# A change to a kernel

A Trainium2 kernel in Tile. Each change is traced through the code before it is run; then its result is given, and at the end why.

## The inputs

From the reference program:

~~~python
D_MODEL = 1024
BATCH = 1
SEQ = 1024
DEPTH = 1
N_META = 16
GRID_W = 64
EXPAND = 2
D_MIX = EXPAND * D_MODEL
GLA_WIDTH = D_MIX // 2
GLA_HEADS = 4
GLA_DV = GLA_WIDTH // GLA_HEADS
GLA_DK = GLA_DV // 2
GLA_KEY_WIDTH = GLA_HEADS * GLA_DK
GLA_GATE_RANK = 16
GLA_TAU = 16.0
GLA_CHUNK = 64
NA_WIDTH = D_MIX - GLA_WIDTH
NA_HEAD_DIM = 64
NA_HEADS = NA_WIDTH // NA_HEAD_DIM
NA_WIN_H_MAX = 8
NA_WIN_W = 16
RMS_EPS = 1e-6
IN_SPLIT_WIDTHS = (GLA_KEY_WIDTH, GLA_KEY_WIDTH, GLA_WIDTH, GLA_GATE_RANK, GLA_GATE_RANK, GLA_WIDTH,
                   NA_WIDTH, NA_WIDTH, NA_WIDTH, NA_WIDTH)
D_IN_PROJ = sum(IN_SPLIT_WIDTHS)
kernel_name = "hybrid_gla_natten_meta_encoder"
_drawn_inputs = setup_inputs
def setup_inputs(seed: int = 0) -> dict:
    key = jax.random.key(seed)
    ks = jax.random.split(key, 16)
    f32 = jnp.float32
    nrm = lambda k, s, sc: jax.random.normal(k, s, f32) * sc
    return {
        "x": nrm(ks[0], (BATCH, SEQ, D_MODEL), 1.0),
        "meta_tokens": nrm(ks[1], (N_META, D_MODEL), 1.0),
        "norm_g": 1.0 + nrm(ks[2], (DEPTH, D_MODEL), 0.02),
        "w_in": nrm(ks[3], (DEPTH, D_MODEL, D_IN_PROJ), D_MODEL ** -0.5),
        "w_decay_fwd": nrm(ks[4], (DEPTH, GLA_GATE_RANK, GLA_KEY_WIDTH), GLA_GATE_RANK ** -0.5),
        "b_decay_fwd": nrm(ks[5], (DEPTH, GLA_KEY_WIDTH), 0.1),
        "w_decay_bwd": nrm(ks[6], (DEPTH, GLA_GATE_RANK, GLA_KEY_WIDTH), GLA_GATE_RANK ** -0.5),
        "b_decay_bwd": nrm(ks[7], (DEPTH, GLA_KEY_WIDTH), 0.1),
        "gla_out_norm_g": 1.0 + nrm(ks[8], (DEPTH, GLA_DV), 0.02),
        "q_norm_g": 1.0 + nrm(ks[9], (DEPTH, NA_HEAD_DIM), 0.02),
        "k_norm_g": 1.0 + nrm(ks[10], (DEPTH, NA_HEAD_DIM), 0.02),
        "rpb": nrm(ks[11], (DEPTH, NA_HEADS, 2 * NA_WIN_H_MAX - 1, 2 * NA_WIN_W - 1), 0.02),
        "meta_bias": nrm(ks[12], (DEPTH, NA_HEADS, N_META), 0.02),
        "w_out": nrm(ks[13], (DEPTH, D_MIX, D_MODEL), D_MIX ** -0.5),
    }
def setup_inputs(seed=0):
    import zlib
    import numpy as np
    out = dict(_drawn_inputs(seed))
    spreads = {}
    factors = {'norm_g': 3.417,
     'b_decay_fwd': 4.758,
     'b_decay_bwd': 4.898,
     'gla_out_norm_g': 7.612,
     'q_norm_g': 8.0,
     'k_norm_g': 8.0,
     'rpb': 8.0,
     'meta_bias': 8.0}
    for name, (base, spread) in spreads.items():
        noise = np.random.default_rng([zlib.crc32(name.encode()), seed]).standard_normal(out[name].shape)
        drawn = base * np.exp(spread * noise) if base else spread * noise
        out[name] = __import__('jax').numpy.asarray(drawn.astype(out[name].dtype))
    for name, factor in factors.items():
        out[name] = (out[name] * factor).astype(out[name].dtype)
    return out
~~~

## The kernel

This version passes the check below. Parts that the changes do not touch are left out, as marked.

~~~python
import heapq
from contextlib import ExitStack
import concourse.bass as bass
import concourse.tile as tile
from concourse import mybir
from concourse._compat import with_exitstack
F32 = mybir.dt.float32
F32R = mybir.dt.float32r
U32 = mybir.dt.uint32
AF = mybir.ActivationFunctionType
OP = mybir.AluOpType
AX = mybir.AxisListType
PSUM = bass.MemoryType.PSUM
DRAM = bass.MemoryType.DRAM
EPS = 1e-6
BIG = 1.0e30
NKB = 8
NPAIR = 8
BLK = 132
MSLOT = 32
START_BLOCK = (0, 1, 3, 5)
NW = 9
class Sched:
    def __init__(self):
        self.pe = 0.0
        self.heap = []
        self.n = 0
        self.filler = None
        self.done = set()
        self.fill = 0.0
    def defer(self, ns, fn):
        state = []
        def once():
            if not state:
                state.append(1)
                fn()
        self.n += 1
        heapq.heappush(self.heap, (self.pe + ns, self.n, once))
        return once
    def adv(self, ns):
        self.pe += ns
        while self.heap and self.heap[0][0] <= self.pe:
            heapq.heappop(self.heap)[2]()
    def flush(self):
        while self.heap:
            heapq.heappop(self.heap)[2]()
    def step_filler(self):
        if self.filler is None:
            return False
        try:
            c = next(self.filler)
        except StopIteration:
            self.filler = None
            return False
        self.adv(c)
        self.fill += c
        return True
    def until(self, key):
        while key not in self.done:
            if not self.step_filler():
                self.flush()
                assert key in self.done, key
# ... lines 63 to 102 left out
):
    nc = tc.nc
    pe, dve, act, pool, sp = nc.tensor, nc.vector, nc.scalar, nc.gpsimd, nc.sync
    S = Sched()
    ctx.enter_context(tc.manual_schedule())
    def f32(ap):
        return ap.bitcast(F32)
    psum = ctx.enter_context(tc.tile_pool(name="psum", bufs=2, space=PSUM))
    dram = ctx.enter_context(tc.tile_pool(name="dram", bufs=1, space=DRAM))
    con = ctx.enter_context(tc.tile_pool(name="con", bufs=1))
    wp = ctx.enter_context(tc.tile_pool(name="wp", bufs=NW))
    shr = ctx.enter_context(tc.tile_pool(name="shr", bufs=4))
    upool_cm = tc.tile_pool(name="upool", bufs=1, side="right")
    upool = upool_cm.__enter__()
    o_scr = dram.tile([16, 128, 1024], F32, name="o_scr")
    v_scr = dram.tile([4, 1024, 256], F32, name="v_scr")
    def ps_tile(tag, name, bufs):
        return psum.tile([128, 512], F32, tag=tag, name=name, bufs=bufs)
    ident = con.tile([128, 128], F32, name="ident")
    epsm = con.tile([128, 8], F32, name="epsm")
    pool.memset(epsm, -0.5)
    gk_t = con.tile([128, 1], F32, name="gk_t")
    qkg_t = con.tile([128, 2], F32, name="qkg_t")
    def rstd(dst, ss, inv_n, eng_n):
        pool.tensor_scalar(dst, ss, inv_n, EPS, OP.mult, OP.add)
        pool.tensor_tensor(dst, dst, epsm[: dst.shape[0], :eng_n], OP.pow)
    pieces = []
    def add_block(key, aps, pack=1):
        pieces.extend((key, i, pack, a) for i, a in enumerate(aps))
# ... lines 132 to 144 left out
    NRAW = 5
    def piece_dma(j):
        if j < len(pieces):
            a = pieces[j][3]
            t = wp.tile([128, 512], F32, tag="raw", name=f"raw{j}", bufs=NRAW)
            sp.dma_start(t[:, : a.shape[1]], a)
            raw[j] = t
    def piece_split(j):
        if j < len(pieces):
            key, i, pack, a = pieces[j]
            n = a.shape[1]
            wh = wp.tile([128, 512], F32R, tag="wh", name=f"wh{j}")
            wl = wp.tile([128, 512], F32R, tag="wl", name=f"wl{j}")
# ... lines 158 to 169 left out
    def pump():
        piece_split(nsplit[0])
        nsplit[0] += 1
    uh = upool.tile([128, NKB, 1024], F32R, name="uh")
    ul = upool.tile([128, NKB, 1024], F32R, name="ul")
    um = upool.tile([128, NKB, 48], F32R, name="um")
    def zt_tile(name, pool_=None):
        if pool_ is not None:
            return pool_.tile([128, 1024], F32, tag="zt2", name=name, bufs=2)
        return shr.tile([128, 1024], F32, tag="zt", name=name, bufs=3)
    gbc = zt_tile("gbc")
    xt = {}
    def x_load(b, q):
        t = zt_tile(f"x{b}")
        if b == 8:
            q.dma_start(t[:16], meta)
        else:
            q.dma_start(t, xp[b])
        xt[b] = t
# ... lines 189 to 191 left out
    for j in range(NRAW):
        piece_dma(j)
    act.dma_start(ident, c_ident)
    act.dma_start(qkg_t, qkg)
    dve.tensor_tensor(gk_t, qkg_t[:, 0:1], qkg_t[:, 1:2], OP.mult)
    dve.tensor_scalar(gk_t, gk_t, 0.125, None, OP.mult)
    pool.memset(f32(um[:, :, 16:32]), 0.0)
    def u_vec(b):
        n = 16 if b == 8 else 128
        t = xt[b]
        j0 = ps_tile("ps", f"j0_{b}", 2)
        j1 = ps_tile("ps", f"j1_{b}", 2)
        st = shr.tile([128, 4], F32, tag="ust", name=f"ust{b}", bufs=2)
        act.activation(j0[:n], t[:n, :512], AF.Square, accum_out=st[:n, 0:1])
        act.activation(j1[:n], t[:n, 512:], AF.Square, accum_out=st[:n, 1:2])
        dve.tensor_tensor(st[:n, 2:3], st[:n, 0:1], st[:n, 1:2], OP.add)
        rstd(st[:n, 3:4], st[:n, 2:3], 1.0 / 1024, 1)
        dve.scalar_tensor_tensor(t[:n], t[:n], st[:n, 3:4], gbc[:n], OP.mult, OP.mult)
    def u_pe(b):
        n = 16 if b == 8 else 128
        t = xt.pop(b)
        for half in range(2):
            pt = ps_tile("pp", f"upt{b}_{half}", 2)
            for kk in range(4):
                k = 4 * half + kk
                pe.transpose(pt[:, kk * n : kk * n + n], t[:n, k * 128 : k * 128 + 128], ident[:n, :n])
            src = pt[:, : 4 * n].rearrange("p (k n) -> p k n", k=4)
            ks = slice(4 * half, 4 * half + 4)
            if b == 8:
                act.activation(um[:, ks, 0:16], src, AF.Copy)
                dve.tensor_tensor(um[:, ks, 32:48], src, f32(um[:, ks, 0:16]), OP.subtract)
            else:
                cs = slice(b * 128, b * 128 + 128)
                act.activation(uh[:, ks, cs], src, AF.Copy)
                dve.tensor_tensor(ul[:, ks, cs], src, f32(uh[:, ks, cs]), OP.subtract)
        S.adv(900)
    def mm3(ps, ah, al, bh, bl, start, stop):
        pe.matmul(ps, ah, bh, start=start, stop=False)
        pe.matmul(ps, ah, bl, start=False, stop=False)
        pe.matmul(ps, al, bh, start=False, stop=stop)
    def natural(key, b, c0, c1, pump_last=False):
        ps = ps_tile("pd", f"pn_{key[0]}{key[1]}_{b}", 2)
        cs = slice(b * 128, b * 128 + 128)
        for k in range(NKB):
            while (key, k) not in split:
                pump()
            wh, wl, last = split[(key, k)]
            mm3(ps[:, : c1 - c0], uh[:, k, cs], ul[:, k, cs], wh[:, c0:c1], wl[:, c0:c1], k == 0, k == NKB - 1)
            if pump_last and last:
                pump()
            yield 3 * (c1 - c0) / 2.4
        return ps
    def transposed(key, half, c0, pump_last=False):
        ps = ps_tile("pd", f"pz_{key[0]}{key[1]}_{c0}_{half}", 2)
        ts = slice(half * 512, half * 512 + 512)
        for k in range(NKB):
            while (key, k) not in split:
                pump()
            wh, wl, last = split[(key, k)]
            ws = slice(c0, c0 + 128)
            mm3(ps, wh[:, ws], wl[:, ws], uh[:, k, ts], ul[:, k, ts], k == 0, k == NKB - 1)
            if pump_last and last:
                pump()
            yield 648
        return ps
    def meta_natural(key, c0, c1):
        ps = ps_tile("pd", f"pm_{key[0]}{key[1]}", 2)
        for k in range(NKB):
            while (key, k) not in split:
                pump()
            wh, wl, last = split[(key, k)]
            pe.matmul(ps[:48, : c1 - c0], um[:, k, :], wh[:, c0:c1], start=k == 0, stop=False)
            pe.matmul(ps[:48, : c1 - c0], um[:, k, :], wl[:, c0:c1], start=False, stop=k == NKB - 1)
            yield 2 * max(107.0, (c1 - c0) / 2.4)
        return ps
    def seq_view(ap):
        return ap.rearrange("p (r b c) -> p b r c", r=16, b=8, c=8)
    zt = {}
    def gate_evac(ps, dst, half):
        act.activation(
            seq_view(dst)[:, 4 * half : 4 * half + 4],
            ps.rearrange("p (b r c) -> p b r c", b=4, r=16, c=8),
            AF.Copy,
        )
    na_stack = ExitStack()
    nap = na_stack.enter_context(tc.tile_pool(name="nap", bufs=1))
    K1 = [nap.tile([128, 9, BLK], F32R, name=f"K1_{a}") for a in range(2)]
    K2 = [nap.tile([128, 9, BLK], F32R, name=f"K2_{a}") for a in range(2)]
    Q2 = [[nap.tile([128, 256], F32R, name=f"Q2_{a}{e}") for e in range(2)] for a in range(2)]
    V0 = nap.tile([128, 8, 128], F32, name="V0")
    V1 = nap.tile([128, 8, 128], F32, name="V1")
    MB = nap.tile([128, 16, 36], F32R, name="MB")
    kmr = nap.tile([128, 36], F32, name="kmr")
    def na_static():
# ... lines 286 to 308 left out
        for lo in (0, 64):
            dve.tensor_copy(MB[lo : lo + 16], mbv[lo : lo + 16])
        mh = shr.tile([128, 1024], F32R, tag="zt", name="mh", bufs=3)
        mhv = mh[:, 0:576].rearrange("p (h m) -> p h m", h=16)
        for lo in (32, 96):
            dve.tensor_copy(mhv[lo : lo + 32], mbv[lo : lo + 32])
            dve.tensor_tensor(MB[lo : lo + 32], mbv[lo : lo + 32], f32(mhv[lo : lo + 32]), OP.subtract)
    nat, vnat, kvm = {}, {}, {}
    def dense_na(p):
        key = ("na", p)
        vn = nap.tile([128, 8, 128], F32, tag="vnat", name=f"vnat{p}")
        vnat[p] = vn
        nat[p] = []
        def tile_evac(ps, b):
            sq = nap.tile([128, 256], F32, tag="sq", name=f"sq{p}_{b}", bufs=2)
            ss = nap.tile([128, 4], F32, tag="ss", name=f"ss{p}_{b}", bufs=2)
            act.activation(sq, ps[:, 0:256], AF.Square)
            act.activation(vn[:, b, :], ps[:, 256:384], AF.Copy)
            dve.tensor_reduce(ss, sq.rearrange("p (a d) -> p a d", a=4), AX.X, OP.add)
            rstd(ss, ss, 1.0 / 64, 4)
            def fin():
                qk = nap.tile([128, 256], F32, tag="nat", name=f"nat{p}_{b}", bufs=12)
                dve.tensor_tensor(
                    qk.rearrange("p (a d) -> p a d", a=4),
                    ps[:, 0:256].rearrange("p (a d) -> p a d", a=4),
                    ss[:, :, None].to_broadcast([128, 4, 64]),
                    OP.mult,
                )
                nat[p].append(qk)
            S.defer(2200, fin)
        for b in range(8):
            if p == 0:
                if b + 1 < 8:
                    u_vec(b + 1)
                if b == 7:
                    na_static()
                    wt_load(0)
                    wt_load(1)
            ps = yield from natural(key, b, 0, 384)
            tile_evac(ps, b)
            if b == 2:
                ps = yield from meta_natural(key, 128, 384)
                kv = nap.tile([16, 256], F32, tag="kvm", name=f"kvm{p}", bufs=1)
                tmp = nap.tile([16, 256], F32, tag="kvt", name=f"kvt{p}", bufs=1)
                sm = nap.tile([16, 2], F32, tag="kvs", name=f"kvs{p}", bufs=1)
                act.activation(tmp, ps[32:48, 0:256], AF.Copy)
                dve.tensor_tensor(kv, ps[0:16, 0:256], tmp, OP.add)
                act.activation(tmp[:, 0:128], kv[:, 0:128], AF.Square)
                dve.tensor_reduce(sm, tmp[:, 0:128].rearrange("p (a d) -> p a d", a=2), AX.X, OP.add)
                rstd(sm, sm, 1.0 / 64, 2)
                def fin_m():
                    dve.tensor_tensor(
                        kv[:, 0:128].rearrange("p (a d) -> p a d", a=2),
                        kv[:, 0:128].rearrange("p (a d) -> p a d", a=2),
                        sm[:, :, None].to_broadcast([16, 2, 64]),
                        OP.mult,
                    )
                S.defer(2200, fin_m)
                kvm[p] = kv
            if p == 0 and b + 1 < 8:
                u_pe(b + 1)
                if b + 3 < 8:
                    x_load(b + 3, sp)
        S.defer(3500, lambda: S.done.add(("nat", p)))
        g = zt_tile(f"ng{p}")
        zt[("ng", p)] = g
        for half in range(2):
            ps = yield from transposed(key, half, 384, pump_last=half == 1)
            gate_evac(ps, g, half)
        act.activation(g, g, AF.Silu)
        yield 0
    def k_prep(p):
        vn, kv = vnat[p], kvm[p]
        sp.dma_start(V0[0:32], vn[0:32])
        sp.dma_start(V0[36:92], vn[32:88])
        sp.dma_start(V1[4:100], vn[32:128])
        for g in range(4):
            for b in (g, g + 4):
                sp.dma_start(V0[32:36, b], kv[4 * g : 4 * g + 4, 128:256])
                sp.dma_start(V1[0:4, b], kv[4 * g : 4 * g + 4, 128:256])
        for b, g in ((2, 3), (7, 0)):
            sp.dma_start(V0[124:128, b], kv[4 * g : 4 * g + 4, 128:256])
            sp.dma_start(V1[100:104, b], kv[4 * g : 4 * g + 4, 128:256])
        pm = ps_tile("pt", f"kmt{p}", 1)
        pe.transpose(pm[:, 0:16], kv[:, 0:128], ident[:16, :16])
        dve.tensor_scalar(
            kmr[:, 0:32].rearrange("p (a m) -> p a m", a=2),
            pm[:, None, 0:16].to_broadcast([128, 2, 16]),
            gk_t, None, OP.mult,
        )
        dve.tensor_scalar(kmr[:, 32:36], pm[:, 0:4], gk_t, None, OP.mult)
        km = kmr.rearrange("p (b m) -> p b m", b=9)
        for a in range(2):
            r = slice(64 * a, 64 * a + 64)
            o = slice(64 - 64 * a, 128 - 64 * a)
            ms = slice(MSLOT, MSLOT + 4)
            dve.tensor_copy(K1[a][r, :, ms], km[r])
            dve.tensor_tensor(K2[a][r, :, ms], km[r], f32(K1[a][r, :, ms]), OP.subtract)
            dve.tensor_copy(K2[a][o, :, ms], f32(MB[o, 2 * p + a]).rearrange("p (b m) -> p b m", b=9))
        yield ("w", 110)
        for hb in range(2):
            pt = ps_tile("pp", f"kt{p}_{hb}", 2)
            for bb in range(4):
                pe.transpose(pt[:, bb * 128 : bb * 128 + 128], nat[p][4 * hb + bb][:, 128:256], ident)
            src = pt.rearrange("p (b t) -> p b t", b=4)
            bs = slice(4 * hb, 4 * hb + 4)
            for a in range(2):
                r = slice(64 * a, 64 * a + 64)
                for d0, s0, n in ((0, 0, 32), (36, 32, 96)):
                    act.activation(K1[a][r, bs, d0 : d0 + n], src[r, :, s0 : s0 + n], AF.Copy, scale=gk_t[r])
                    dve.scalar_tensor_tensor(
                        K2[a][r, bs, d0 : d0 + n], src[r, :, s0 : s0 + n], gk_t[r],
                        f32(K1[a][r, bs, d0 : d0 + n]), OP.mult, OP.subtract,
                    )
                o = slice(64 - 64 * a, 128 - 64 * a)
                e0, e1 = 4 * hb, 4 * hb + 4 + hb
                pool.tensor_scalar(K1[a][o, e0:e1], f32(K1[a][r, e0:e1]), 1.0, 0.0, OP.mult, OP.add)
            yield ("w", 430)
    Q1 = {}
    def q_prep(p, i):
        pt = ps_tile("pt", f"qt{p}_{i}", 1)
        for bb in range(2):
            pe.transpose(pt[:, bb * 128 : bb * 128 + 128], nat[p][2 * i + bb][:, 0:128], ident)
        src = pt[:, 0:256].rearrange("p (b r c) -> p b r c", b=2, r=16, c=8)
        def v(ap):
            return ap.rearrange("p (r b c) -> p b r c", r=16, b=2, c=8)
        for a in range(2):
            r = slice(64 * a, 64 * a + 64)
            o = slice(64 - 64 * a, 128 - 64 * a)
            q2 = Q2[a][i % 2]
            q1 = nap.tile([128, 256], F32R, tag=f"Q1_{a}", name=f"Q1_{p}{a}{i}", bufs=2)
            act.activation(v(q2[r]), src[r], AF.Copy)
            dve.tensor_tensor(v(q1[o]), src[r], v(f32(q2[r])), OP.subtract)
            if i == 0:
                dve.tensor_copy(q1[r], f32(q2[r]))
            else:
                pool.tensor_scalar(q1[r], f32(q2[r]), 1.0, 0.0, OP.mult, OP.add)
            Q1[a] = (q1, q2)
    wt = {}
    def wt_load(head):
        if head < 16:
            t = nap.tile([128, 808], F32, tag="wt", name=f"wt{head}", bufs=3)
            sp.dma_start(t, wtab[head])
            wt[head] = t
    def chunks(i, R):
        w = 92 if R == 0 else 100
        if i in (0, 3):
            tail = 128 if R == 0 else 104
            return [(0, w), (w, w), (2 * w, tail)]
        return [(c * w, w) for c in range(4)]
    def qk(p, i, R, a):
        sb = START_BLOCK[i]
        w, k0 = (92, 0) if R == 0 else (100, 32)
        ps = ps_tile("ps", f"s{p}{i}{R}{a}", 2)
        q1, q2 = Q1[a]
        qs = slice(R * 128, R * 128 + 128)
        dst = ps[:, 0 : 4 * w].rearrange("p (b t) -> p b t", b=4)
        pe.matmul(dst, q1[:, qs], K1[a][:, sb : sb + 4, k0 : k0 + w], start=True, stop=False)
        pe.matmul(dst, q2[:, qs], K2[a][:, sb : sb + 4, k0 : k0 + w], start=False, stop=True)
        return ps
    NAT_NS = 8 * 3 * NKB * 160.0 + 2 * NKB * 107.0
    GATE_NS = 2 * NKB * 648.0
    GLA_NS = 4 * NKB * 648.0 + NKB * 214.0 + 2 * NKB * 120.0 + 8 * 3 * NKB * 120.0
    def attn(p):
        yield ("need", ("nat", p))
        yield from k_prep(p)
        q_prep(p, 0)
        yield ("w", 220)
        yield ("gap", 5500)
        units = [(i, R) for i in range(4) for R in range(2)]
        prev = None
        po = {}
        f0 = S.fill
        f1 = (p + 1) * (NAT_NS + GATE_NS) + (NAT_NS if p < 7 else GLA_NS - 9000.0)
        def softmax(u):
            i, R = u
            n = sum(chunks(i, R)[-1])
            mx = nap.tile([128, 4], F32, tag="mx", name=f"mx{p}{i}{R}", bufs=2)
            sm = nap.tile([128, 4], F32, tag="sm", name=f"sm{p}{i}{R}", bufs=2)
            Ps, norms = [], []
            for a in range(2):
                ps = qk(p, i, R, a)
                P = nap.tile([128, 400], F32, tag="P", name=f"P{p}{i}{R}{a}", bufs=4)
                off = (92 if i == 0 else 0) if R == 0 else 404 + (100 if i == 0 else 0)
                dve.tensor_tensor_reduce(
                    P[:, :n], ps[:, :n], wt[2 * p + a][:, off : off + n],
                    1.0, -3.0e38, OP.add, OP.max, mx[:, a : a + 1],
                )
                dve.tensor_scalar(mx[:, 2 + a : 3 + a], mx[:, a : a + 1], -1.0, None, OP.mult)
                act.activation(P[:, :n], P[:, :n], AF.Exp, bias=mx[:, 2 + a : 3 + a], accum_out=sm[:, a : a + 1])
                Ps.append(P)
            def norm(a):
                dve.reciprocal(sm[:, 2 + a : 3 + a], sm[:, a : a + 1])
                r = sm[:, 2 + a : 3 + a]
                if a == 0:
                    dve.tensor_scalar(Ps[a][:, :n], Ps[a][:, :n], r, None, OP.mult)
                else:
                    pool.tensor_scalar(Ps[a][:, :n], Ps[a][:, :n], r, 0.0, OP.mult, OP.add)
            return Ps, [S.defer(1500, lambda: norm(0)), S.defer(2100, lambda: norm(1))]
        def transposes(u, Ps, norm):
            i, R = u
            ch = chunks(i, R)
            PT = []
            for a in range(2):
                norm[a]()
                pp = ps_tile("pp", f"pp{p}{i}{R}{a}", 2)
                for c, (c0, w) in enumerate(ch):
                    pe.transpose(pp[:w, c * 128 : c * 128 + 128], Ps[a][:, c0 : c0 + w], ident)
                t = nap.tile([128, 512], F32, tag="PT", name=f"PT{p}{i}{R}{a}", bufs=3)
                w = ch[0][1]
                act.activation(t[:w, 0:256], pp[:w, 0:256], AF.Copy)
                w = ch[2][1]
                e = 128 * len(ch)
                dve.tensor_copy(t[:w, 256:e], pp[:w, 256:e])
                PT.append(t)
            return PT
        def pv(u, PT):
            i, R = u
            ch = chunks(i, R)
            if i % 2 == 0 and R == 0:
                po[0] = ps_tile("po", f"po{p}{i}", 1)
            u4 = (i % 2) * 2 + R
            V = V0 if R == 0 else V1
            for c, (c0, w) in enumerate(ch):
                for a in range(2):
                    pe.matmul(
                        po[0][64 * a : 64 * a + 64, u4 * 128 : u4 * 128 + 128],
                        V[:w, START_BLOCK[i] + c, 64 * a : 64 * a + 64],
                        PT[a][:w, c * 128 : c * 128 + 128],
                        start=c == 0, stop=c == len(ch) - 1,
                    )
            if u4 == 3:
                i0 = i - 1
                g = zt[("ng", p)]
                gv = g.rearrange("p (r i c) -> p i r c", r=16, i=4, c=16)[:, i0 : i0 + 2]
                dve.tensor_tensor(gv, po[0].rearrange("p (i r c) -> p i r c", i=2, r=16, c=16), gv, OP.mult)
                if i == 3:
                    sp.dma_start(o_scr[8 + p], g)
        for s in range(len(units) + 1):
            PT = None
            if prev is not None:
                PT = transposes(*prev)
# ... lines 551 to 574 left out
    G = {}
    def dense_gz(h):
        key = ("gz", h)
        q = zt_tile(f"gq{h}", gpool[0] if h % 2 else None)
        k = zt_tile(f"gk{h}", gpool[0] if h % 2 else None)
        for half in range(2):
# ... lines 581 to 585 left out
        ps = ps_tile("pd", f"pkm{h}", 2)
        for kk in range(NKB):
            wh, wl, _ = split[(key, kk)]
            pe.matmul(ps[:, 0:48], wh[:, 128:256], um[:, kk, :], start=kk == 0, stop=False)
            pe.matmul(ps[:, 0:16], wl[:, 128:256], um[:, kk, 0:16], start=False, stop=kk == NKB - 1)
            yield 214
        km = shr.tile([128, 32], F32, tag="gkm", name=f"gkm{h}", bufs=2)
        act.activation(km[:, 16:32], ps[:, 32:48], AF.Copy)
        dve.tensor_tensor(km[:, 0:16], ps[:, 0:16], km[:, 16:32], OP.add)
        kmT_g[h] = km
        for half in range(2):
            ps = yield from transposed(key, half, 128, pump_last=half == 1)
            gate_evac(ps, k, half)
        gz[h] = (q, k)
        S.done.add(("gz", h))
        yield 0
    rst = shr.tile([128, 9, 32], F32, tag="rst", name="rst", bufs=1)
    def r_prep():
        RS = G["RS"]
        pool.memset(f32(RS[96:128]), 0.0)
        for b in range(9):
            n = 16 if b == 8 else 128
            pt = ps_tile("pt", f"rt{b}", 1)
            pe.transpose(pt[:32, :n], rst[:n, b], ident[:n, :n])
            if b == 8:
                d = [RS[32 * j : 32 * j + 32, 1024:1040] for j in range(3)]
                s = pt[:32, :16]
            else:
                d = [seq_view(RS[32 * j : 32 * j + 32, 0:1024])[:, b] for j in range(3)]
                s = pt[:32, :128].rearrange("p (r c) -> p r c", r=16)
            act.activation(d[0], s, AF.Copy)
            dve.tensor_tensor(d[1], s, f32(d[0]), OP.subtract)
            act.activation(d[2], s, AF.Copy)
            yield ("w", 107)
            yield ("gap", 800)
    def gv_tile(h, name):
        if h == 0:
            return nap.tile([128, 256], F32, tag="nat", name=name, bufs=12)
        return gpool[0].tile([128, 256], F32, tag="gvst", name=name, bufs=2)
    def dense_gv(h):
        key = ("gv", h)
        n = 288 if h == 0 else 256
        for b in range(8):
            ps = yield from natural(key, b, 0, n, pump_last=b == 7)
            vt = gv_tile(h, f"gvst{h}_{b}")
            act.activation(vt, ps[:, :256], AF.Copy)
            if h == 0:
                act.activation(rst[:, b], ps[:, 256:288], AF.Copy)
            sp.dma_start(v_scr[h].rearrange("(r b c) d -> b r c d", r=16, b=8, c=8)[b], vt)
            if b == 2:
                ps = yield from meta_natural(key, 0, n)
                vm = shr.tile([16, 256], F32, tag="gvm", name=f"gvm{h}", bufs=2)
                tmp = gv_tile(h, f"gvt{h}")
                act.activation(tmp[:16], ps[32:48, :256], AF.Copy)
                dve.tensor_tensor(vm, ps[0:16, :256], tmp[:16], OP.add)
                vm_g[h] = vm
                if h == 0:
                    act.activation(rst[0:16, 8], ps[32:48, 256:288], AF.Copy)
                    dve.tensor_tensor(rst[0:16, 8], ps[0:16, 256:288], rst[0:16, 8], OP.add)
        S.defer(1600, lambda: S.done.add(("gv", h)))
        yield 0
    def dense_gg(h):
        key = ("gg", h)
        g = gpool[0].tile([128, 2, 1024], F32, tag="gt", name=f"gt{h}")
        for f in range(2):
            for half in range(2):
                ps = yield from transposed(key, half, 128 * f, pump_last=f == 1 and half == 1)
                gate_evac(ps, g[:, f], half)
        act.activation(g, g, AF.Silu)
        gts[h] = g
        S.done.add(("gg", h))
        yield 0
    def gla_static():
        gp = gpool[0]
        G["wd"] = [gp.tile([128, 512], F32R, name=f"wd{d}") for d in range(2)]
        G["RS"] = gp.tile([128, 1040], F32R, name="RS")
        G["bd"] = gp.tile([128, 2, 4], F32, name="bd")
        G["gn"] = gp.tile([128, 256], F32, name="gn")
        G["tri"] = gp.tile([128, 2, 128], F32, name="tri")
        G["ones"] = gp.tile([128, 128], F32, name="ones")
        G["wst"] = []
        for d in range(2):
            st = gp.tile([128, 1024], F32, tag="ga", name=f"wdst{d}", bufs=2)
# ... lines 669 to 675 left out
    def wd_prep():
        for d in range(2):
            st, w = G["wst"][d], G["wd"][d]
            pool.memset(f32(w[96:128]), 0.0)
            dve.tensor_copy(w[0:96], st[0:96, 0:512])
            dve.tensor_copy(st[64:96, 512:1024], f32(w[64:96]))
            dve.tensor_tensor(w[64:96], st[64:96, 0:512], st[64:96, 512:1024], OP.subtract)
    T16 = 1.0 / 16.0
    GG_NS = 4 * NKB * 648.0
    SEG_NS = [GG_NS + GLA_NS] * 3 + [GG_NS + 2 * 16 * 4 * 648.0]
    def gla(h):
# ... lines 687 to 690 left out
        km, vm = kmT_g[h], vm_g[h]
        RS, wd, bd, ones = G["RS"], G["wd"], G["bd"], G["ones"]
        v = gp.tile([128, 8, 256], F32, tag="v", name=f"v{h}")
        sp.dma_start(v, v_scr[h].rearrange("(n p) d -> p n d", p=128))
        hs = slice(h * 128, h * 128 + 128)
        Qs, Ks, cs, am = [None, None], [None, None], [None, None], [None, None]
        mt = gp.tile([128, 64], F32, tag="mt", name=f"mt{h}")
        ma, mm_, mg = mt[:, 0:16], mt[:, 16:32], mt[:, 32:48]
        def logsig(ps, d, a, m, n):
            act.activation(a, ps[:, :n], AF.Abs, bias=bd[:, d, h : h + 1])
            dve.tensor_scalar(m, ps[:, :n], bd[:, d, h : h + 1], 0.0, OP.add, OP.min)
        def decay_pe(d):
            a = gp.tile([128, 1024], F32, tag="ga", name=f"ga{h}{d}", bufs=2)
            m = gp.tile([128, 1024], F32, tag="gm", name=f"gm{h}{d}", bufs=2)
            am[d] = (a, m)
            for half in range(2):
                ps = ps_tile(("pp", "ps")[d], f"pdec{h}{d}{half}", 2)
                es = slice(half * 512, half * 512 + 512)
                pe.matmul(ps, wd[d][:, hs], RS[:, es], start=True, stop=True)
                logsig(ps, d, a[:, es], m[:, es], 512)
            act.activation(a, a, AF.Exp, scale=-1.0)
            act.activation(a, a, AF.Ln, bias=1.0)
        def decay_scan(d):
            a, m = am[d]
            dve.tensor_tensor(m, m, a, OP.subtract)
            for n in range(8):
                ns = slice(n * 128, n * 128 + 128)
                s_in, s_out = m[:, ns], a[:, ns]
                if d == 1:
                    s_in, s_out = s_in[:, ::-1], s_out[:, ::-1]
                dve.tensor_tensor_scan(s_out, ones, s_in, 0.0, OP.mult, OP.add)
            av = a.rearrange("p (n t) -> p n t", n=8)
            mv = m.rearrange("p (n t) -> p n t", n=8)
            mid, last = (63, 127) if d == 0 else (64, 0)
            dve.tensor_tensor(mv, av, av[:, :, mid : mid + 1].to_broadcast([128, 8, 128]), OP.subtract)
            c = gp.tile([128, 8], F32, tag=f"c{d}", name=f"c{h}{d}")
            dve.tensor_copy(c, av[:, :, mid])
            if d == 0:
                dve.tensor_tensor(c[:, 1:8], c[:, 1:8], mv[:, 0:7, last], OP.add)
            else:
                dve.tensor_tensor(c[:, 0:7], c[:, 0:7], mv[:, 1:8, last], OP.add)
            Qs[d], Ks[d], cs[d] = a, m, c
        def decay_exp(d):
            act.activation(cs[d], cs[d], AF.Exp, scale=T16)
            act.activation(Qs[d], Ks[d], AF.Exp, scale=T16)
            act.activation(Ks[d], Ks[d], AF.Exp, scale=-T16)
        def decay_mul(d):
            dve.tensor_tensor(Ks[d], Ks[d], k, OP.mult)
            pool.tensor_tensor(Qs[d], Qs[d], q, OP.mult)
        pm = ps_tile("pt", f"pdm{h}", 1)
        pe.matmul(pm[:, 0:16], wd[0][:, hs], RS[:, 1024:1040], start=True, stop=True)
        decay_pe(1)
        logsig(pm, 0, ma, mm_, 16)
        decay_pe(0)
        act.activation(ma, ma, AF.Exp, scale=-1.0)
        act.activation(ma, ma, AF.Ln, bias=1.0)
        yield ("w", 970)
        yield ("gap", 3500)
        decay_scan(1)
        yield ("gap", 3500)
        decay_exp(1)
        decay_scan(0)
        dve.tensor_tensor(mm_, mm_, ma, OP.subtract)
        dve.tensor_tensor_scan(mg, ones[:, 0:16], mm_, 0.0, OP.mult, OP.add)
        dve.tensor_scalar(mt[:, 48:49], mg[:, 15:16], T16, None, OP.mult)
        yield ("gap", 2500)
        decay_mul(1)
        yield ("gap", 1500)
        act.activation(ma, mg, AF.Exp, scale=-T16, bias=mt[:, 48:49])
        decay_exp(0)
        yield ("gap", 500)
        dve.tensor_tensor(ma, ma, km[:, 0:16], OP.mult)
        sf0 = gp.tile([128, 256], F32, tag="tf", name=f"sm{h}", bufs=2)
        SB = gp.tile([128, 8, 256], F32, tag="SB", name=f"SB{h}")
        def state(d, n):
            ns = slice(n * 128, n * 128 + 128)
            pt = ps_tile("pt", f"pk{h}{d}{n}", 1)
            pe.transpose(pt[:, 0:128], Ks[d][:, ns], ident)
            kn = gp.tile([128, 128], F32, tag="kn", name=f"kn{h}{d}{n}", bufs=3)
            act.activation(kn, pt[:, 0:128], AF.Copy)
            def u():
                ps = ps_tile("pp", f"pu{h}{d}{n}", 2)
                pe.matmul(ps[:, 0:256], kn, v[:, n], start=True, stop=True)
                return ps
            return u
        nxt = state(1, 7)
        yield ("w", 107)
        for n in range(7, 0, -1):
# ... lines 779 to 784 left out
            if n < 7:
                T = gp.tile([128, 256], F32, tag="tb", name=f"tb{h}{n}", bufs=2)
# ... lines 787 to 790 left out
            if n == 6:
                pt = ps_tile("pt", f"pkt{h}", 1)
                pe.transpose(pt[:16, 0:128], ma, ident)
                kn_m = gp.tile([16, 128], F32, tag="kmn", name=f"kmn{h}")
# ... lines 795 to 798 left out
                ps = ps_tile("ps", f"pum{h}", 2)
# ... lines 800 to 802 left out
        SF = sf0
# ... lines 804 to 806 left out
        def post(n, po):
            st = gp.tile([128, 2], F32, tag="post", name=f"post{h}{n}", bufs=2)
            on = gp.tile([128, 256], F32, tag="on", name=f"on{h}{n}", bufs=2)
            act.activation(on, po[:, 0:256], AF.Square, accum_out=st[:, 0:1])
            rstd(st[:, 1:2], st[:, 0:1], 1.0 / 256, 1)
            def p1():
                dve.scalar_tensor_tensor(on, po[:, 0:256], st[:, 1:2], G["gn"], OP.mult, OP.mult)
            def p2():
                f1()
                pt = ps_tile("pt", f"po{h}{n}t", 1)
                for f in range(2):
                    pe.transpose(pt[:, f * 128 : f * 128 + 128], on[:, f * 128 : f * 128 + 128], ident)
                og = gp.tile([128, 2, 128], F32, tag="og", name=f"og{h}{n}", bufs=2)
                dve.tensor_tensor(
                    og, pt[:, 0:256].rearrange("p (f t) -> p f t", f=2), gt[:, :, n * 128 : n * 128 + 128], OP.mult
                )
                sp.dma_start(o_scr[2 * h : 2 * h + 2, :, n * 128 : n * 128 + 128].rearrange("f p t -> p f t"), og)
# ... lines 824 to 826 left out
        for n in range(8):
            ns = slice(n * 128, n * 128 + 128)
            u = state(0, n) if n < 7 else None
            pa = ps_tile("ps", f"pa{h}{n}", 2)
            for d in range(2):
                pe.matmul(pa[:, d * 128 : d * 128 + 128], Ks[d][:, ns], Qs[d][:, ns], start=True, stop=True)
            at = gp.tile([128, 128], F32, tag="at", name=f"at{h}{n}", bufs=2)
# ... lines 834 to 842 left out
            if u is not None:
                ps = u()
                T = gp.tile([128, 256], F32, tag="tb", name=f"tf{h}{n}", bufs=2)
                dve.tensor_tensor(T, ps[:, 0:256], SF, OP.add)
                SF = gp.tile([128, 256], F32, tag="tf", name=f"sf{h}{n}", bufs=2)
# ... lines 848 to 856 left out
    def out_proj():
        steps = [(g, n) for g in (2, 3, 0, 1) for n in range(8)]
        ld, oh, ol = {}, {}, {}
        def load(j):
            if j < len(steps):
                g, n = steps[j]
                t = gpool[0].tile([128, 4, 128], F32, tag="oin", name=f"oin{g}_{n}", bufs=3)
                sp.dma_start(t, o_scr[4 * g : 4 * g + 4, :, n * 128 : n * 128 + 128].rearrange("f p t -> p f t"))
                ld[j] = t
        def x_in(n):
            if n < 8:
                sp.dma_start(acc[:, n], x[n * 128 : n * 128 + 128])
        def halves(j):
            if j < len(steps):
                g, n = steps[j]
                t = ld.pop(j)
                o = shr.tile([128, 2, 4, 128], F32R, tag="zt", name=f"oh{g}_{n}", bufs=3)
                oh[j], ol[j] = o[:, 0], o[:, 1]
                act.activation(oh[j], t, AF.Copy)
                dve.tensor_tensor(ol[j], t, f32(oh[j]), OP.subtract)
# ... lines 877 to 880 left out
        acc = ostack.enter_context(tc.tile_pool(name="op", bufs=1, side="right")).tile([128, 8, 1024], F32, name="acc")
# ... lines 882 to 889 left out
                ps = ps_tile("pd", f"pout{g}_{n}_{f}", 2)
# ... lines 891 to 908 left out
    for _ in range(NW):
# ... lines 910 to 912 left out
    def fill_na():
        for p in range(NPAIR):
            yield from dense_na(p)
        yield from dense_gz(0)
        yield from dense_gv(0)
    S.filler = fill_na()
# ... lines 919 to 924 left out
    gpool[0] = gstack.enter_context(tc.tile_pool(name="gp", bufs=1))
    gla_static()
    def fill_gla():
        for h in range(4):
            yield from dense_gg(h)
            if h < 3:
                yield from dense_gz(h + 1)
                yield from dense_gv(h + 1)
        yield from out_proj()
    S.fill = 0.0
    S.filler = fill_gla()
# ... lines 936 to 945 left out
_INS = [
# ... lines 947 to 949 left out
def _layout(i):
# ... lines 951 to 953 left out
    L = {}
# ... lines 955 to 966 left out
    def pack(t):
        return t.reshape(4, 2, 128, 256).transpose(0, 2, 1, 3).reshape(4, 128, 512)
# ... lines 969 to 981 left out
    L["qkg"] = np.stack([np.tile(a[n][0], 2) for n in ("q_norm_g", "k_norm_g")], axis=1)
# ... lines 983 to 986 left out
    for rows, lead, tail in ((list(range(4)) + [None] + list(range(4, 11)), 0, 36), (list(range(-4, 8)), 1, 4)):
# ... lines 988 to 1002 left out
    grp = np.concatenate([np.arange(16), np.arange(16), np.arange(4)])
    L["mbias"] = np.tile(a["meta_bias"][0][:, grp].reshape(1, 576), (128, 1))
# ... lines 1005 to 1035 left out
def kernel(**inputs):
# ... lines 1037 to 1042 left out
    for name in _INS:
        arr = _np.ascontiguousarray(lay[name])
        arrays[f"in_{name}_dram"] = arr
        args.append(nc.dram_tensor(f"in_{name}_dram", arr.shape, mybir.dt.from_np(arr.dtype), kind="ExternalInput").ap())
    args.append(nc.dram_tensor("out_0_dram", (1024, 1024), F32, kind="ExternalOutput").ap())
# ... lines 1048 to 1052 left out
~~~

## The check

Each version is built for the chip and then run in the instruction-level simulator with its race detector on. The run must end, and the outputs must be finite and agree with the reference within bounds. A version can fail by a data race, a semaphore race, a deadlock, NaN or inf, wrong values, a read of memory that it has not written, or a refusal by the build. The simulator fills memory that was never written with NaN and refuses most reads of bytes that still belong to an earlier tile. Tile gives a tile its slot at its first write; tiles of one tag take their slots in the order in which the code first writes them, while other ready work may be reordered; a deadlock over slots is found when the kernel is built. The race detector takes semaphore waits and drains, with what follows from them, as order. Queue order serves between TensorE's matmuls and transposes, except in the row-tile case below; on another engine it does not order a compute instruction's write after an earlier compute instruction's read, whatever the distance. It also counts as data races, when nothing orders them, two engines on one PSUM bank and 32-partition quadrant, reads included; two matmuls from different row tiles of one tiling mode into one bank and quadrant; and two Pool instructions in which different Q7 cores both read or both write the same 16 partitions, the cores being counted from each operand's start partition. A wait on an engine's compute instruction covers its earlier compute instructions. Most reads of SBUF or PSUM bytes last written under another tensor's name are refused, padding included.

## Change 1, to the kernel above

~~~diff
--- before.py
+++ after.py
@@ -210,20 +210,21 @@
     def u_pe(b):
         n = 16 if b == 8 else 128
         t = xt.pop(b)
+        if b == 8:
+            hi, lo, ts = um, um, (slice(0, 16), slice(32, 48))
+        else:
+            hi, lo, ts = uh, ul, (slice(b * 128, b * 128 + 128),) * 2
+        src = []
         for half in range(2):
             pt = ps_tile("pp", f"upt{b}_{half}", 2)
             for kk in range(4):
                 k = 4 * half + kk
                 pe.transpose(pt[:, kk * n : kk * n + n], t[:n, k * 128 : k * 128 + 128], ident[:n, :n])
-            src = pt[:, : 4 * n].rearrange("p (k n) -> p k n", k=4)
+            src.append(pt[:, : 4 * n].rearrange("p (k n) -> p k n", k=4))
+            act.activation(hi[:, 4 * half : 4 * half + 4, ts[0]], src[half], AF.Copy)
+        for half in range(2):
             ks = slice(4 * half, 4 * half + 4)
-            if b == 8:
-                act.activation(um[:, ks, 0:16], src, AF.Copy)
-                dve.tensor_tensor(um[:, ks, 32:48], src, f32(um[:, ks, 0:16]), OP.subtract)
-            else:
-                cs = slice(b * 128, b * 128 + 128)
-                act.activation(uh[:, ks, cs], src, AF.Copy)
-                dve.tensor_tensor(ul[:, ks, cs], src, f32(uh[:, ks, cs]), OP.subtract)
+            dve.tensor_tensor(lo[:, ks, ts[1]], src[half], f32(hi[:, ks, ts[0]]), OP.subtract)
         S.adv(900)
     def mm3(ps, ah, al, bh, bl, start, stop):
         pe.matmul(ps, ah, bh, start=start, stop=False)
@@ -255,14 +256,13 @@
             yield 648
         return ps
     def meta_natural(key, c0, c1):
-        ps = ps_tile("pd", f"pm_{key[0]}{key[1]}", 2)
+        ps = ps_tile("pt", f"pm_{key[0]}{key[1]}", 1)
         for k in range(NKB):
             while (key, k) not in split:
                 pump()
             wh, wl, last = split[(key, k)]
             pe.matmul(ps[:48, : c1 - c0], um[:, k, :], wh[:, c0:c1], start=k == 0, stop=False)
             pe.matmul(ps[:48, : c1 - c0], um[:, k, :], wl[:, c0:c1], start=False, stop=k == NKB - 1)
-            yield 2 * max(107.0, (c1 - c0) / 2.4)
         return ps
     def seq_view(ap):
         return ap.rearrange("p (r b c) -> p b r c", r=16, b=8, c=8)
@@ -335,7 +335,7 @@
                     OP.mult,
                 )
                 nat[p].append(qk)
-            S.defer(2200, fin)
+            S.defer(1800, fin)
         for b in range(8):
             if p == 0:
                 if b + 1 < 8:
@@ -347,7 +347,8 @@
             ps = yield from natural(key, b, 0, 384)
             tile_evac(ps, b)
             if b == 2:
-                ps = yield from meta_natural(key, 128, 384)
+                ps = meta_natural(key, 128, 384)
+                yield 2 * NKB * 107.0
                 kv = nap.tile([16, 256], F32, tag="kvm", name=f"kvm{p}", bufs=1)
                 tmp = nap.tile([16, 256], F32, tag="kvt", name=f"kvt{p}", bufs=1)
                 sm = nap.tile([16, 2], F32, tag="kvs", name=f"kvs{p}", bufs=1)
@@ -364,6 +365,7 @@
                         OP.mult,
                     )
                 S.defer(2200, fin_m)
+                sp.dma_start(vm_scr[p], kv[:, 128:256])
                 kvm[p] = kv
             if p == 0 and b + 1 < 8:
                 u_pe(b + 1)
@@ -377,20 +379,32 @@
             gate_evac(ps, g, half)
         act.activation(g, g, AF.Silu)
         yield 0
-    def k_prep(p):
-        vn, kv = vnat[p], kvm[p]
+    vm_scr = dram.tile([NPAIR, 16, 128], F32, name="vm_scr")
+    def v_load(p):
+        vn = vnat[p]
         sp.dma_start(V0[0:32], vn[0:32])
         sp.dma_start(V0[36:92], vn[32:88])
         sp.dma_start(V1[4:100], vn[32:128])
-        for g in range(4):
-            for b in (g, g + 4):
-                sp.dma_start(V0[32:36, b], kv[4 * g : 4 * g + 4, 128:256])
-                sp.dma_start(V1[0:4, b], kv[4 * g : 4 * g + 4, 128:256])
+        vm = vm_scr[p]
+        grp = vm.rearrange("(g m) d -> m g d", g=4)
+        for half in range(2):
+            bs = slice(4 * half, 4 * half + 4)
+            sp.dma_start(V0[32:36, bs], grp)
+            sp.dma_start(V1[0:4, bs], grp)
         for b, g in ((2, 3), (7, 0)):
-            sp.dma_start(V0[124:128, b], kv[4 * g : 4 * g + 4, 128:256])
-            sp.dma_start(V1[100:104, b], kv[4 * g : 4 * g + 4, 128:256])
+            sp.dma_start(V0[124:128, b], vm[4 * g : 4 * g + 4])
+            sp.dma_start(V1[100:104, b], vm[4 * g : 4 * g + 4])
+    def k_prep(p):
+        kv = kvm[p]
         pm = ps_tile("pt", f"kmt{p}", 1)
         pe.transpose(pm[:, 0:16], kv[:, 0:128], ident[:16, :16])
+        srcs = []
+        for hb in range(2):
+            pt = ps_tile("pp", f"kt{p}_{hb}", 2)
+            for bb in range(4):
+                pe.transpose(pt[:, bb * 128 : bb * 128 + 128], nat[p][4 * hb + bb][:, 128:256], ident)
+            srcs.append(pt.rearrange("p (b t) -> p b t", b=4))
+        yield ("w", 970)
         dve.tensor_scalar(
             kmr[:, 0:32].rearrange("p (a m) -> p a m", a=2),
             pm[:, None, 0:16].to_broadcast([128, 2, 16]),
@@ -398,32 +412,31 @@
         )
         dve.tensor_scalar(kmr[:, 32:36], pm[:, 0:4], gk_t, None, OP.mult)
         km = kmr.rearrange("p (b m) -> p b m", b=9)
+        ms = slice(MSLOT, MSLOT + 4)
+        parts = ((0, 0, 32), (36, 32, 96))
+        rows = (slice(0, 64), slice(64, 128))
+        for hb in range(2):
+            bs = slice(4 * hb, 4 * hb + 4)
+            for a in range(2):
+                r = rows[a]
+                for d0, s0, n in parts:
+                    act.activation(K1[a][r, bs, d0 : d0 + n], srcs[hb][r, :, s0 : s0 + n], AF.Copy, scale=gk_t[r])
         for a in range(2):
-            r = slice(64 * a, 64 * a + 64)
-            o = slice(64 - 64 * a, 128 - 64 * a)
-            ms = slice(MSLOT, MSLOT + 4)
+            r, o = rows[a], rows[1 - a]
             dve.tensor_copy(K1[a][r, :, ms], km[r])
             dve.tensor_tensor(K2[a][r, :, ms], km[r], f32(K1[a][r, :, ms]), OP.subtract)
             dve.tensor_copy(K2[a][o, :, ms], f32(MB[o, 2 * p + a]).rearrange("p (b m) -> p b m", b=9))
-        yield ("w", 110)
         for hb in range(2):
-            pt = ps_tile("pp", f"kt{p}_{hb}", 2)
-            for bb in range(4):
-                pe.transpose(pt[:, bb * 128 : bb * 128 + 128], nat[p][4 * hb + bb][:, 128:256], ident)
-            src = pt.rearrange("p (b t) -> p b t", b=4)
             bs = slice(4 * hb, 4 * hb + 4)
+            e1 = 4 * hb + 4 + hb
             for a in range(2):
-                r = slice(64 * a, 64 * a + 64)
-                for d0, s0, n in ((0, 0, 32), (36, 32, 96)):
-                    act.activation(K1[a][r, bs, d0 : d0 + n], src[r, :, s0 : s0 + n], AF.Copy, scale=gk_t[r])
+                r, o = rows[a], rows[1 - a]
+                for d0, s0, n in parts:
                     dve.scalar_tensor_tensor(
-                        K2[a][r, bs, d0 : d0 + n], src[r, :, s0 : s0 + n], gk_t[r],
+                        K2[a][r, bs, d0 : d0 + n], srcs[hb][r, :, s0 : s0 + n], gk_t[r],
                         f32(K1[a][r, bs, d0 : d0 + n]), OP.mult, OP.subtract,
                     )
-                o = slice(64 - 64 * a, 128 - 64 * a)
-                e0, e1 = 4 * hb, 4 * hb + 4 + hb
-                pool.tensor_scalar(K1[a][o, e0:e1], f32(K1[a][r, e0:e1]), 1.0, 0.0, OP.mult, OP.add)
-            yield ("w", 430)
+                pool.tensor_scalar(K1[a][o, 4 * hb : e1], f32(K1[a][r, 4 * hb : e1]), 1.0, 0.0, OP.mult, OP.add)
     Q1 = {}
     def q_prep(p, i):
         pt = ps_tile("pt", f"qt{p}_{i}", 1)
@@ -471,10 +484,11 @@
     GLA_NS = 4 * NKB * 648.0 + NKB * 214.0 + 2 * NKB * 120.0 + 8 * 3 * NKB * 120.0
     def attn(p):
         yield ("need", ("nat", p))
-        yield from k_prep(p)
         q_prep(p, 0)
         yield ("w", 220)
-        yield ("gap", 5500)
+        yield from k_prep(p)
+        S.defer(1500, lambda: v_load(p))
+        yield ("gap", 5000)
         units = [(i, R) for i in range(4) for R in range(2)]
         prev = None
         po = {}
@@ -515,11 +529,13 @@
                 for c, (c0, w) in enumerate(ch):
                     pe.transpose(pp[:w, c * 128 : c * 128 + 128], Ps[a][:, c0 : c0 + w], ident)
                 t = nap.tile([128, 512], F32, tag="PT", name=f"PT{p}{i}{R}{a}", bufs=3)
-                w = ch[0][1]
-                act.activation(t[:w, 0:256], pp[:w, 0:256], AF.Copy)
-                w = ch[2][1]
-                e = 128 * len(ch)
-                dve.tensor_copy(t[:w, 256:e], pp[:w, 256:e])
+                w, e = ch[0][1], 128 * len(ch)
+                parts = [(w, 0, e)] if ch[-1][1] == w else [(w, 0, 256), (ch[2][1], 256, e)]
+                for w, e0, e1 in parts:
+                    if a == 0:
+                        act.activation(t[:w, e0:e1], pp[:w, e0:e1], AF.Copy)
+                    else:
+                        dve.tensor_copy(t[:w, e0:e1], pp[:w, e0:e1])
                 PT.append(t)
             return PT
         def pv(u, PT):
@@ -603,21 +619,23 @@
     def r_prep():
         RS = G["RS"]
         pool.memset(f32(RS[96:128]), 0.0)
+        pts = []
         for b in range(9):
             n = 16 if b == 8 else 128
-            pt = ps_tile("pt", f"rt{b}", 1)
-            pe.transpose(pt[:32, :n], rst[:n, b], ident[:n, :n])
-            if b == 8:
-                d = [RS[32 * j : 32 * j + 32, 1024:1040] for j in range(3)]
-                s = pt[:32, :16]
-            else:
-                d = [seq_view(RS[32 * j : 32 * j + 32, 0:1024])[:, b] for j in range(3)]
-                s = pt[:32, :128].rearrange("p (r c) -> p r c", r=16)
-            act.activation(d[0], s, AF.Copy)
-            dve.tensor_tensor(d[1], s, f32(d[0]), OP.subtract)
-            act.activation(d[2], s, AF.Copy)
-            yield ("w", 107)
-            yield ("gap", 800)
+            if b % 4 == 0:
+                pts.append(ps_tile(("ps", "pp", "pt")[b // 4], f"rt{b}", 1 if b == 8 else 2))
+            pe.transpose(pts[-1][:32, b % 4 * 128 : b % 4 * 128 + n], rst[:n, b], ident[:n, :n])
+        yield ("w", 970)
+        def dst(j, q):
+            rows = RS[32 * j : 32 * j + 32]
+            return rows[:, 1024:1040] if q == 2 else seq_view(rows[:, 0:1024])[:, 4 * q : 4 * q + 4]
+        src = [pts[q][:32].rearrange("p (b r c) -> p b r c", b=4, r=16) for q in range(2)] + [pts[2][:32, :16]]
+        for j in (0, 2):
+            for q in range(3):
+                act.activation(dst(j, q), src[q], AF.Copy)
+        for q in range(3):
+            dve.tensor_tensor(dst(1, q), src[q], f32(dst(0, q)), OP.subtract)
+        yield ("gap", 2500)
     def gv_tile(h, name):
         if h == 0:
             return nap.tile([128, 256], F32, tag="nat", name=name, bufs=12)
@@ -633,7 +651,8 @@
                 act.activation(rst[:, b], ps[:, 256:288], AF.Copy)
             sp.dma_start(v_scr[h].rearrange("(r b c) d -> b r c d", r=16, b=8, c=8)[b], vt)
             if b == 2:
-                ps = yield from meta_natural(key, 0, n)
+                ps = meta_natural(key, 0, n)
+                yield 2 * NKB * 120.0
                 vm = shr.tile([16, 256], F32, tag="gvm", name=f"gvm{h}", bufs=2)
                 tmp = gv_tile(h, f"gvt{h}")
                 act.activation(tmp[:16], ps[32:48, :256], AF.Copy)
@@ -708,6 +727,7 @@
                 es = slice(half * 512, half * 512 + 512)
                 pe.matmul(ps, wd[d][:, hs], RS[:, es], start=True, stop=True)
                 logsig(ps, d, a[:, es], m[:, es], 512)
+        def decay_ln(a):
             act.activation(a, a, AF.Exp, scale=-1.0)
             act.activation(a, a, AF.Ln, bias=1.0)
         def decay_scan(d):
@@ -737,13 +757,15 @@
         def decay_mul(d):
             dve.tensor_tensor(Ks[d], Ks[d], k, OP.mult)
             pool.tensor_tensor(Qs[d], Qs[d], q, OP.mult)
+        act.preload_act_table_set("natural_log_exp_and_others")
         pm = ps_tile("pt", f"pdm{h}", 1)
         pe.matmul(pm[:, 0:16], wd[0][:, hs], RS[:, 1024:1040], start=True, stop=True)
         decay_pe(1)
+        decay_ln(am[1][0])
         logsig(pm, 0, ma, mm_, 16)
         decay_pe(0)
-        act.activation(ma, ma, AF.Exp, scale=-1.0)
-        act.activation(ma, ma, AF.Ln, bias=1.0)
+        decay_ln(am[0][0])
+        decay_ln(ma)
         yield ("w", 970)
         yield ("gap", 3500)
         decay_scan(1)
~~~

### Trace

1. The hunks in order:
- `u_pe`: both "pp" tiles are filled and copied by ACT, then two DVE subtractions follow.
- `meta_natural`: tag "pd" (2 buffers) becomes "pt" (1 buffer), and the inner yields go.
- `fin` is deferred 1800 instead of 2200.
- `dense_na`: plain call, `yield 2 * NKB * 107.0`, and a new DMA of `kv[:, 128:256]` to `vm_scr[p]`.
- `v_load` is split out of `k_prep`, with the meta V rows from DRAM.
- `k_prep`: "pt" and two "pp" tiles are held over `("w", 970)`, with ACT, DVE and Pool work regrouped.
- `attn`: `q_prep` comes first and `v_load` is deferred by 1500.
- `transposes`: one engine evacuates each `a`.
- `r_prep`: nine transposes go into three banks.
- `dense_gv`: plain call, then `yield 2 * NKB * 120.0`.
- `gla`: `decay_ln`, and `act.preload_act_table_set`.

2. `u_pe`. For b=1, `hi` is `uh`, `lo` is `ul`, and the columns are 128:256. Half 0 writes k 0..3 and half 1 writes k 4..7. For b=8, `um` columns 0:16 and 32:48 are used with n=16. Two "pp" tiles live together fit two buffers, and each DVE read follows the ACT write of the same `hi` slice. The bytes written are those of before.

3. V rows. `grp` has shape (m=4, g=4, d=128), with element [m,g] equal to row 4g+m. Half 0 puts g into blocks 0..3 and half 1 into 4..7; the old loop gave b in (g, g+4) the rows 4g..4g+3, so they are equal. The tails are (2, g=3) and (7, g=0), as before. `vm_scr` is one tile under its own name, written in `dense_na` before ("nat", p) is done. Could `fin_m` disturb it? That function writes columns 0:128 only. The name `vm_scr` is bound in the outer function before the generator body executes, because `S.filler` is set later.

4. Does `v_load(p)` come before `vnat[p+1]` overwrites? For p=0 the NA part ends at 32432 ns of fill, and ("nat", 0) is set about 3500 later. The waits of 220 and 970 and the 1500 deferral bring this to about 38600, while the gates run to 42800. The first `vn` write of p=1 is later still. The gap of 5000 exceeds 1500, so the first `pv` also follows the load.

5. `k_prep`. ACT writes K1[a] positions 0:32 and 36:132 for each half; DVE writes 32:36. The Pool copy of `4*hb : e1` covers blocks 0:4 and then 4:9, after all of these in code. K2 subtracts the K1 values already written. Block 8 has only meta columns, as before. "pp" holds two tiles over 970 ns of work; deferred functions visible at that point (`fin`, `fin_m`) allocate no PSUM. No row is lost.

6. `transposes`. For i=1, R=0: w=92 throughout, e=512, one copy over 92 rows that were all written. For i=0, R=0: widths 92, 92, 128, so the parts are (92, 0:256) and (128, 256:384). For i=3, R=1: 100, 100, 104. Every read row was written by a transpose.

7. `r_prep`. b=0..3 go to "ps" at columns 0, 128, 256, 384; b=4..7 to "pp"; b=8 to "pt" with 16 columns. The source (4,16,8) matches `seq_view` blocks 4q..4q+3. PSUM rows 0:32 feed RS rows 0, 32 and 64; row group 1 is source minus group 0, as before. `rst[:16, 8]` is written. The shapes agree.

8. `decay_ln(am[1][0])` and `decay_ln(am[0][0])` come after both halves of `logsig`; `decay_ln(ma)` follows the `pm` read. Values are unchanged. The preload names a set that the Trainium skill lists as holding both exp and ln; the skill does not describe this call itself.

9. `meta_natural` with "pt". The call is now atomic: 16 matmuls write `ps[:48]` in the only "pt" slot. Then comes `yield 2 * NKB * 107.0` (1712 ns) or `yield 2 * NKB * 120.0` (1920 ns), and only after it `act.activation(tmp..., ps[32:48...])` and the DVE add. Question: can anything write another "pt" tile between the yield and those readers? `step_filler` does `c = next(self.filler)` and then `self.adv(c)`, which pops every deferred function due in those 1712 or 1920 ns, before the filler resumes. The foreground may also resume if its gap has run out. The old tag "pd" is taken in the printed code by filler-side functions only, so it had no such reader left behind.

10. Candidates for that window. In `gla`, `p2` does `pt = ps_tile("pt", f"po{h}{n}t", 1)`, two transposes, then the DVE product into `og`. `state` takes "pt", transposes and copies with ACT to `kn`. `q_prep` takes "pt" and copies with ACT. Take `p2` landing inside the 1920 ns:
- PE: transposes of `po..t` need the slot of `pm_gv..`.
- The slot is free once the ACT `tmp` copy and the DVE `vm` add have read it.
- DVE: `og` is emitted before `vm`, and `og` waits for those transposes.

With `tc.manual_schedule()` taken to keep emission order on each engine, this closes a cycle. The Trainium skill states that ScalarE and VectorE queues are strict FIFO. For `state` the cycle goes through ACT: the `kn` copy stands before the `tmp` copy.

11. Does the window get hit? During `gla(h)` the filler runs `dense_gg(h)` (20736 ns), `dense_gz(h+1)` (about 22400), then `dense_gv(h+1)`, whose meta call comes after three blocks of 2880, near 52000 of a segment of 68144. That is about three quarters through, where the forward loop with its `state(0, n)` and `post` per chunk is plausible. Three heads pass through it. A 1920 ns step is longer than several printed gaps (500, 1500), so the foreground often resumes right behind it. In `attn`, meta of p+1 occupies fill 54320 to 56032 for p=0; whether `q_prep` lands there depends on the pacing.

12. The pacing of the `attn` loop, the deferral of `p2` in `post`, and the driver in `run` are left out, so the hit is likely and not proved. No printed line drains or guards "pt" over the yield.

13. Weighing: indices, values and operands of the other hunks close, and the DRAM detour is carried by tracked tiles. The one open place is the single "pt" slot held over a yield while its readers are not yet emitted. If another "pt" tile is emitted there, the slot cycle would be found when the kernel is built, before any run. The forecast is a deadlock over that slot, with real uncertainty because the pacing is unseen.

Verdict before the run: it deadlocks (chance of passing: 38 in 100).

### Result

The version deadlocked.

~~~text
DeadlockException: Deadlock detected!
Tile pk005_8301 (needed by I-8302, InstMatmult from kernel.py::790) is waiting for a slot of tag 'pt' of pool 'psum' (bufs=1); all of that tag's slots are held by pm_gv1_8284.
If the tiles on a line above must be live at the same time, raise bufs= for their tag or give some of them another tag.
  line 1070, in kernel: with tile.TileContext(nc) as tc:
~~~

## Trying a fix

Steps 9 to 11 found this. `pm_gv1_8284` is `dense_gv(1)`'s meta tile, held over `yield 2 * NKB * 120.0`; `pk005_8301` is `state(0, 5)` of `gla(0)`, whose matmul I-8302 wants the single "pt" slot. `dense_na` has the same slip, so both readers must precede their yield.

~~~diff
--- before.py
+++ after.py
@@ -349,5 +349,4 @@
             if b == 2:
                 ps = meta_natural(key, 128, 384)
-                yield 2 * NKB * 107.0
                 kv = nap.tile([16, 256], F32, tag="kvm", name=f"kvm{p}", bufs=1)
                 tmp = nap.tile([16, 256], F32, tag="kvt", name=f"kvt{p}", bufs=1)
@@ -355,4 +354,5 @@
                 act.activation(tmp, ps[32:48, 0:256], AF.Copy)
                 dve.tensor_tensor(kv, ps[0:16, 0:256], tmp, OP.add)
+                yield 2 * NKB * 107.0
                 act.activation(tmp[:, 0:128], kv[:, 0:128], AF.Square)
                 dve.tensor_reduce(sm, tmp[:, 0:128].rearrange("p (a d) -> p a d", a=2), AX.X, OP.add)
@@ -653,5 +653,4 @@
             if b == 2:
                 ps = meta_natural(key, 0, n)
-                yield 2 * NKB * 120.0
                 vm = shr.tile([16, 256], F32, tag="gvm", name=f"gvm{h}", bufs=2)
                 tmp = gv_tile(h, f"gvt{h}")
@@ -662,4 +661,5 @@
                     act.activation(rst[0:16, 8], ps[32:48, 256:288], AF.Copy)
                     dve.tensor_tensor(rst[0:16, 8], ps[0:16, 256:288], rst[0:16, 8], OP.add)
+                yield 2 * NKB * 120.0
         S.defer(1600, lambda: S.done.add(("gv", h)))
         yield 0
~~~

All reads of each meta tile now stand before any other code can take "pt", so a later "pt" tile waits only for instructions already emitted. Slot counts and advanced time stay the same. `k_prep` and `r_prep` still hold "pt" over `("w", 970)`; that is safe if the left-out driver steps no filler there. The build got as far as `gla(0)`, which supports this. A later fault that the deadlock hid remains possible. Chance of passing: 85 in 100.

The patched version passed the check.

The patched version passed, so the slot deadlock is gone and no second fault showed in the check; it was not run on a chip. The patch cures the fault by moving two yields. It gives up placing other ACT and DVE work ahead of the meta copies in that window. The `dense_na` move was not tested alone. `k_prep` and `r_prep` still hold "pt" over `("w", 970)`; the forecast guessed at the left-out driver there.

## Why change 1 failed

The readers of a tile in a one-slot tag must not stand, on their engines, behind work that waits for the next tile of that tag; emitting them all before any code that may take the tag ensures this. The rule comes from slots being given at the first write, in the code's order, and freed by readers that then stand too late. Before the change, tag "pd" protected these lines: it had two buffers and, in the printed code, only filler-side users.

On a chip. The build stops while the instructions are being ordered, so no program exists and nothing reaches a chip.

The trace in hindsight. Steps 9 and 10 decided it, including the variant "For `state` the cycle goes through ACT", which matches the tile named.

Step 11 is false in "three blocks of 2880": for h+1 ≥ 1, n is 256, so a block is 8 × 3 × 256 / 2.4 = 2560 ns. "near 52000" is therefore 20736 + 22448 + 7680 = 50864 of 68144, still about three quarters.

Step 13 is too narrow in "The one open place". `k_prep` holds `kmt{p}` and `r_prep` holds `rt8`, both in the one-slot tag "pt", over `yield ("w", 970)` before their readers are emitted. The patched version keeps both and passes, so no "pt" tile that deadlocks falls in those windows, but the trace weighed `k_prep`'s only for the visible deferred functions, and `r_prep`'s not at all.

The first result settles the doubt of steps 11 and 12 for `gv1`: the forward loop does land in the window. Those steps rested on left-out pacing in `attn`, `post` and `run`. No run showed the `p2` and `q_prep` collisions. The patched version keeps the other hunks, and they pass together.

To carry over. When a PSUM tile in a filler generator moves to a one-slot tag that foreground code also uses, check that every reader of the tile is emitted before the next yield, or that nothing which can run in that yield takes the tag.
